# Two-layer trunk: gated linear attention, then differential attention, in split precision

A Trainium2 kernel in Tile, and a series of changes to it. Each change is traced through the code, then its result is given.

The kernel takes 16 meta rows and 512 input rows of width 1024 through a gated linear attention layer with 4 heads and a differential attention layer with 8 heads. fp32 operands of the large matmuls are cut into a high and a low F32R part, and three products are summed in PSUM. A prologue squares, scales and transposes the rows block by block, leaving part of the residual in `hT` and the normalised input in `xh` and `xl`. `Weaver` holds projection generators and issues their steps between the steps of the main stream, while `Weights` loads and splits weights ahead of use. The PE runs in program order throughout, Activation and DVE do so in the prologue, and otherwise data dependencies and tag slots order the work.

## The inputs

The reference program's inputs, by name, type and shape:

~~~text
x: float32 [1, 512, 1024]
meta: float32 [16, 1024]
g_norm: float32 [2, 1024]
gla_w_in: float32 [1, 1024, 6160]
gla_w_gate_up: float32 [1, 16, 1024]
gla_b_gate: float32 [1, 1024]
gla_gnorm: float32 [1, 2048]
gla_w_out: float32 [1, 2048, 1024]
diff_w_in: float32 [1, 1024, 8192]
diff_lam: float32 [1, 4, 128]
diff_gnorm: float32 [1, 256]
diff_w_out: float32 [1, 2048, 1024]
rel_bias: float32 [32, 8]
g_final: float32 [1024]
~~~

## The kernel

This version passes the check below. Parts that the changes do not touch are left out, as marked.

~~~python
import math
from collections import deque
from contextlib import ExitStack
import numpy as np
import concourse.bass as bass
import concourse.tile as tile
from concourse import mybir
from concourse._compat import with_exitstack
F32 = mybir.dt.float32
F32R = mybir.dt.float32r
I32 = mybir.dt.int32
AF = mybir.ActivationFunctionType
ALU = mybir.AluOpType
AX = mybir.AxisListType
PSUM = bass.MemoryType.PSUM
P = 128
D = 1024
NM = 16
M3 = 96
NR = 512
L = NM + NR
DI = 2048
KT = D // P
HT = L // 2
G_HEADS, G_HK, G_HV = 4, 256, 512
D_HEADS = 8
RANK = 16
EPS = 1e-6
LAM_INIT = 0.8 - 0.6 * math.exp(-0.3)
NEG = -1.0e30
DECAY_LIMIT = -60.0
NBUCK = 32
TLEN = 656
MASKS = ("diag", 1, 2, 4, 8, 16, 32, 64)
def shape_constants():
    ident = np.eye(P, dtype=np.float32)
    j, i = np.arange(P)[:, None], np.arange(P)[None, :]
    tri = (j <= i).astype(np.float32)
    levels = [ident]
    for s in MASKS[1:]:
        same = (j // (2 * s)) == (i // (2 * s))
        levels.append((same & (j % (2 * s) < s) & (i % (2 * s) >= s)).astype(np.float32))
    short = np.zeros((32, NM + 2), np.float32)
    g = np.arange(32)
# ... lines 45 to 48 left out
    for t in range(TLEN):
# ... lines 50 to 54 left out
        else:
            large = 16 + int(math.log(n / 16.0) / math.log(8.0) * 16 + 1e-9)
            hot[min(large, NBUCK - 1), t] = 1.0
    return {"ident": ident, "tri": tri, "levels": np.stack(levels), "hot": hot, "short": short}
class Weaver:
    def __init__(self):
        self.queue, self.late, self.left = deque(), [], 0.0
    def add(self, gen, us=0.0):
        self.queue.append(gen)
        self.left += us
        return gen
    def defer(self, us, fn):
        self.late.append([us, fn])
    def spent(self, us):
        for d in self.late:
            d[0] -= us
        while self.late and self.late[0][0] <= 0:
            self.late.pop(0)[1]()
    def fill(self, us):
        while us > 0 and self.queue:
            try:
                c = next(self.queue[0])
            except StopIteration:
                self.queue.popleft()
                continue
            us -= c
            self.left -= c
            self.spent(c)
    def finish(self, gen=None):
        while self.queue and (gen is None or gen in self.queue):
            self.fill(0.1)
    def settle(self):
        while self.late:
            if self.queue:
                self.fill(0.1)
            else:
                self.late.pop(0)[1]()
class Weights:
    def __init__(self, load, split):
        self.load, self.split = load, split
        self.todo, self.raws, self.ready = deque(), deque(), deque()
    def want(self, key, subs):
        for i, sub in enumerate(subs):
            self.todo.append((key if i == 0 else None, sub))
    def preload(self):
        self.raws.append(self.load(*self.todo[0][0]))
    def ahead(self):
        if self.todo:
            key, sub = self.todo.popleft()
            if key is not None:
                self.raw = self.raws.popleft() if self.raws else self.load(*key)
                nxt = next((k for k, _ in self.todo if k is not None), None)
                if nxt is not None:
                    self.raws.append(self.load(*nxt))
            self.ready.append(self.split(self.raw, *sub))
    def take(self):
        if not self.ready:
            self.ahead()
        w = self.ready.popleft()
        if not self.ready:
            self.ahead()
        return w
@with_exitstack
def trunk(ctx, tc, x, meta, g_norm, gla_w_in, gla_w_gate_up, gla_b_gate, gla_gnorm, gla_w_out,
# ... lines 119 to 121 left out
    act, dve, pe, pool, sp = nc.scalar, nc.vector, nc.tensor, nc.gpsimd, nc.sync
    ctx.enter_context(tc.manual_schedule(engines={mybir.EngineType.PE}))
    x = x[0]
    g_w_in, g_w_up, g_b, g_gn, g_w_out = (
        gla_w_in[0], gla_w_gate_up[0], gla_b_gate, gla_gnorm[0], gla_w_out[0])
    d_w_in, d_lam, d_gn, d_w_out = diff_w_in[0], diff_lam[0], diff_gnorm[0], diff_w_out[0]
    cp = ctx.enter_context(tc.tile_pool(name="cp", bufs=1))
    wp = ctx.enter_context(tc.tile_pool(name="wp", bufs=2))
    dp = ctx.enter_context(tc.tile_pool(name="dp", bufs=2, space=bass.MemoryType.DRAM))
    pp_pool = ctx.enter_context(tc.tile_pool(name="pp", bufs=2, space=PSUM))
    ps_pool = ctx.enter_context(tc.tile_pool(name="ps", bufs=4, space=PSUM))
    xp = ctx.enter_context(tc.tile_pool(name="xp", bufs=1))
    kp = ctx.enter_context(tc.tile_pool(name="kp", bufs=1))
    uid = [0]
    def T(p, shape, dt, tag, **kw):
        uid[0] += 1
        return p.tile(shape, dt, tag=tag, name=f"{tag}_{uid[0]}", **kw)
    def pp_tile():
        return T(pp_pool, [P, 2, 512], F32, "pp")
    def ps_tile():
        return T(ps_pool, [P, 512], F32, "ps")
    def h2(t):
        return t.rearrange("p (a b) -> p a b", a=2)
    def split(hi, lo, src, scale=None):
        if scale is None:
            act.activation(hi, src, AF.Copy)
            dve.tensor_tensor(lo, src, hi.bitcast(F32), op=ALU.subtract)
        else:
            act.activation(hi, src, AF.Copy, scale=scale)
            dve.scalar_tensor_tensor(lo, src, scale, hi.bitcast(F32), op0=ALU.mult, op1=ALU.subtract)
    def load_w(w, r0, nk, c0):
        ncol = 2048 // nk
        t = T(wp, [P, nk, ncol], F32, "raw")
        sp.dma_start(t, w[r0:r0 + nk * P, c0:c0 + ncol].rearrange("(k p) c -> p k c", p=P))
        return t
    def split_w(raw, ca, into=None):
        nk, ncol = raw.shape[1], raw.shape[2] // 2
        wh, wl = into() if into else [T(wp, [P, nk, ncol], F32R, tag) for tag in ("wh", "wl")]
        for ks in (slice(0, nk // 2), slice(nk // 2, nk)):
            split(wh[:, ks, :], wl[:, ks, :], raw[:, ks, ca:ca + ncol])
        return wh, wl
    W = Weaver()
    ws = Weights(load_w, split_w)
    def mm3(ps, a, b, first=True, last=True):
        pairs = ((a[0], b[0]), (a[0], b[1]), (a[1], b[0]))
        for n, (l, r) in enumerate(pairs):
            pe.matmul(ps, l, r, start=first and n == 0, stop=last and n == 2)
    def split3(dst, src, lo, scale=None):
        kw = {} if scale is None else {"scale": scale}
        hi = dst[:32].bitcast(F32)
        act.activation(dst[:32], src, AF.Copy, **kw)
        act.activation(dst[96 - lo:128 - lo], src, AF.Copy, **kw)
        if scale is None:
            dve.tensor_tensor(dst[lo:lo + 32], src, hi, op=ALU.subtract)
        else:
            dve.scalar_tensor_tensor(dst[lo:lo + 32], src, scale, hi, op0=ALU.mult, op1=ALU.subtract)
    def project(w, xs, n0, nn, banks, ks=range(KT)):
        (wh, wl), (xh, xl) = w, xs
        nk = wh.shape[1]
        for k in ks:
            for n, (a, b) in enumerate(((wh, xh), (wh, xl), (wl, xh))):
                for i, bank in enumerate(banks):
                    pe.matmul(bank, a[:, k, :], b[:, k, n0 + i * nn:n0 + (i + 1) * nn],
                              start=k == 0 and n == 0, stop=k == nk - 1 and n == 2)
            yield 3 * len(banks) * max(nn / 2400.0, 0.107)
    def run(gen):
        for _ in gen:
            pass
    def rstd_of(dst, ss, n, np_=P):
        dve.tensor_scalar(dst, ss, 1.0 / n, EPS, op0=ALU.mult, op1=ALU.add)
        pool.tensor_tensor(dst, dst, mhalf[:np_, :dst.shape[1]], op=ALU.pow)
    BLK = [(0, NM)] + [(NM + P * b, P) for b in range(4)]
    class Head:
        pass
    xh = T(xp, [P, KT, L], F32R, "xh")
    xl = T(xp, [P, KT, L], F32R, "xl")
    xs = (xh, xl)
    b_all = T(kp, [P, KT, L], F32, "keep")
    gctx = ctx.enter_context(ExitStack())
    hp = gctx.enter_context(tc.tile_pool(name="hp", bufs=1))
    hT = T(hp, [P, KT, L], F32, "hT")
    gp = gctx.enter_context(tc.tile_pool(name="gp", bufs=1))
    tp = gctx.enter_context(tc.tile_pool(name="tp", bufs=5))
    def tmp():
        return T(tp, [P, L], F32, "t")
    ones = cp.tile([P, P], F32, name="ones")
    dve.memset(ones, 1.0)
    one1 = ones[:, 0:1]
    mhalf = cp.tile([P, 8], F32, name="mhalf")
    dve.memset(mhalf, -0.5)
    warm = ps_tile()
    def warm_up(n):
        for _ in range(n):
            pe.matmul(warm[:, :P], ones, ones, start=True, stop=True)
    warm_up(10)
    ident = cp.tile([P, P], F32, name="ident")
    sp.dma_start(ident, c_ident)
    xt = []
    grows = T(gp, [16, P], F32, "vm0")
    for b, tag in enumerate(("S", "qs", "ks", "qsh", "qsl")):
        t0, n = BLK[b]
        t = T(gp, [P, D], F32, tag)
        sp.dma_start(t[:n], meta if b == 0 else x[(b - 1) * P:b * P])
        xt.append(t)
        if b == 2:
            sp.dma_start(grows, g_norm.rearrange("l (k p) -> (l k) p", p=P))
    glr_raw = T(gp, [P, KT, RANK], F32, "a0")
    sp.dma_start(glr_raw, g_w_in[:, 6144:6160].rearrange("(k p) c -> p k c", p=P))
    def want_cols(w, cols):
        for c in cols:
            ws.want((w, 0, KT, c), [(0,), (P,)])
    want_cols(g_w_in, [2048, 2048 + 256])
    ws.preload()
    wup = T(gp, [P, D], F32, "S1")
    dve.memset(wup, 0.0)
    for r in (0, 32, 64):
        sp.dma_start(wup[r:r + RANK], g_w_up)
    for r in (16, 80):
        sp.dma_start(wup[r:r + 1], g_b)
    tri = cp.tile([P, P], F32, name="tri")
    sp.dma_start(tri, c_tri)
    short = cp.tile([32, NM + 2], F32, name="short")
    sp.dma_start(short, c_short)
    gn_sb = cp.tile([P, 16], F32, name="gn_sb")
    sp.dma_start(gn_sb, g_gn.rearrange("(k p) -> p k", p=P))
    dg_sb = cp.tile([P, 2], F32, name="dg_sb")
    sp.dma_start(dg_sb, d_gn.rearrange("(k p) -> p k", p=P))
    act.preload_act_table_set("natural_log_exp_and_others")
    glr = [T(gp, [P, KT, 96], F32R, tag) for tag in ("kd", "kdt0")]
    for t in glr:
        dve.memset(t.bitcast(F32), 0.0)
    gs = T(gp, [P, L], F32R, "a1")
    dve.memset(gs.bitcast(F32), 1.0)
    yt = [T(gp, [P, 4, L], F32, f"y{i}") for i in range(2)]
    xm0 = T(gp, [P, D], F32, "S0")
    sums0 = T(gp, [P, 10], F32, "sums0")
    raws = {}
    def squares(b):
        sq = T(gp, [P, D], F32, "z")
        n = BLK[b][1]
        act.activation(sq[:n], xt[b][:n], AF.Square, accum_out=sums0[:n, b:b + 1])
    def factor(b):
        n = BLK[b][1]
        rstd_of(sums0[:n, 5 + b:6 + b], sums0[:n, b:b + 1], D, n)
    def scaled(b, halves=range(2)):
        n = BLK[b][1]
        for i in halves:
            o = yt[i][:, b - 1, :512] if b else xm0[:NM, i * 512:(i + 1) * 512]
            dve.tensor_scalar(o, xt[b][:n, i * 512:(i + 1) * 512], sums0[:n, 5 + b:6 + b], None, op0=ALU.mult)
    def raw_turn(b):
        n = BLK[b][1]
        raws[b] = [ps_tile().rearrange("p (k c) -> p k c", k=4) for _ in range(2)]
        for i, pt in enumerate(raws[b]):
            for k in range(4):
                pe.transpose(pt[:, k, :n], xt[b][:n, (4 * i + k) * P:(4 * i + k + 1) * P], ident[:n, :n])
    def raw_copy(b, i, eng):
        t0, n = BLK[b]
        o, pt = hT[:, 4 * i:4 * i + 4, t0:t0 + n], raws[b][i][:, :, :n]
        if eng is act:
            act.activation(o, pt, AF.Copy)
        else:
            dve.tensor_copy(o, pt)
    def turned(b, ks):
        for k in ks:
            pe.transpose(pts[k][:, (b - 1) * P:b * P], yt[k // 4][:, b - 1, k % 4 * P:(k % 4 + 1) * P], ident)
    ordered = ctx.enter_context(ExitStack())
    ordered.enter_context(tc.manual_schedule(engines={mybir.EngineType.Activation, mybir.EngineType.DVE}))
    squares(0)
    factor(0)
    scaled(0)
    raw_turn(1)
    squares(1)
    factor(1)
    pm0 = ps_tile()
    pm = pm0[:, :KT * NM].rearrange("p (k m) -> p k m", k=KT)
    for k in range(KT):
        pe.transpose(pm[:, k, :], xm0[:NM, k * P:(k + 1) * P], ident[:NM, :NM])
    raw_copy(1, 0, dve)
    squares(2)
    scaled(1)
    factor(2)
    raw_copy(1, 1, act)
    pq = [pp_tile() for _ in range(2)]
    pts = [pq[k // 2][:, k % 2, :] for k in range(4)]
    turned(1, range(4))
    raw_turn(2)
    squares(3)
    scaled(2)
    factor(3)
    pe.transpose(pm0[:, KT * NM:KT * NM + 16], grows, ident[:16, :16])
    turned(2, range(4))
    warm_up(3)
    scaled(3)
    turned(3, range(4))
    squares(4)
    factor(4)
    g_sb = cp.tile([P, 2, KT], F32, name="g_sb")
    dve.tensor_copy(g_sb, pm0[:, KT * NM:KT * NM + 16].rearrange("p (l k) -> p l k", l=2))
    xm = tmp()[:, :KT * NM].rearrange("p (k m) -> p k m", k=KT)
    dve.tensor_tensor(xm, pm, g_sb[:, 0, :].unsqueeze(2).to_broadcast([P, KT, NM]), op=ALU.mult)
    for c in (0, 32, 64):
        split(glr[0][:, :, c:c + RANK], glr[1][:, :, c:c + RANK], glr_raw)
    raw_copy(2, 0, act)
    raw_copy(2, 1, act)
    warm_up(3)
    scaled(4)
    turned(4, range(4))
    split(xh[:, :, :NM], xl[:, :, :NM], xm)
    for k in range(KT):
        if k >= 4:
            pts.append(ps_tile())
            for b in range(1, 5):
                turned(b, [k])
        split(xh[:, k, NM:], xl[:, k, NM:], pts[k], scale=g_sb[:, 0, k:k + 1])
        if k == 2:
            ws.ahead()
    def proj_full(done, xs=xs):
        w = ws.take()
        pp = pp_tile()
        yield from project(w, xs, 0, HT, [pp[:, 0, :HT], pp[:, 1, :HT]])
        done(pp[:, :, :HT])
    def q_gla_qk(hd, s):
        c = 256 * hd
        want_cols(g_w_in, [c, 1024 + c])
        def gen():
            s.qs = T(gp, [P, 2, L], F32, "qs")
            s.ks = T(gp, [P, 2, L], F32, "ks")
            for dst, sc, sign in ((s.qs, 1.0 / 16.0, 1.0), (s.ks, 1.0, -1.0)):
                for i in range(2):
                    e = tmp()
                    src = b_all[:, 2 * hd + i, :]
                    if sign < 0:
                        dve.tensor_scalar(e, src, DECAY_LIMIT, None, op0=ALU.max)
                        src = e
                    act.activation(e, src, AF.Exp, scale=sign)
                    def done(pp):
                        dve.scalar_tensor_tensor(h2(dst[:, i, :]), pp, sc, h2(e), op0=ALU.mult, op1=ALU.mult)
                    yield from proj_full(done)
        return W.add(gen())
    def to_tokens(vt, blocks, c0, one=True):
        if one:
            pq = pp_tile()
            pt, pm = pq[:, 0, :], pq[:32, 1, :P]
        else:
            pt, pm = ps_tile(), ps_tile()[:32, :P]
        pe.transpose(pm, vt[:, c0:c0 + 32], ident)
        for b, (t0, n) in enumerate(blocks[1:]):
            pe.transpose(pt[:, b * P:(b + 1) * P], vt[:, t0:t0 + n], ident)
        return pt, pm
    def q_gla_v(hd, s):
        if hd:
            want_cols(g_w_in, [2048 + 512 * hd, 2048 + 512 * hd + 256])
        def gen():
            s.vm = T(gp, [M3, 512], F32R, "vm0")
            s.v = [T(gp, [P, 4, 512], F32R, f"v{i}") for i in range(2)]
            for m in range(4):
                def done(pp, m=m):
                    vt = tmp()
                    if hd:
                        act.activation(h2(vt), pp, AF.Copy)
                    else:
                        dve.tensor_copy(h2(vt), pp)
                    def post():
                        pt, pm = to_tokens(vt, BLK, 0, hd == 0)
                        cs = slice(m * P, (m + 1) * P)
                        split(s.v[0][:, :, cs], s.v[1][:, :, cs], pt.rearrange("p (b c) -> p b c", b=4))
                        split3(s.vm[:, cs], pm, 32, short[:, NM:NM + 1])
                    W.defer(1.4, post)
                yield from proj_full(done)
        return W.add(gen())
    def gla_gate(hd, s, m, src):
        e, zg = tmp(), tmp()
        act.activation(h2(e), src, AF.Tanh, scale=0.5)
        act.activation(h2(zg), src, AF.Copy, scale=gn_sb[:, 4 * hd + m:4 * hd + m + 1])
        dve.scalar_tensor_tensor(s.z[:, m, :], e, 1.0, zg, op0=ALU.add, op1=ALU.mult)
    def q_gla_z(hd, s, half, raw=False):
        want_cols(g_w_in, [4096 + 512 * hd + 256 * half])
        def gen():
            if half == 0:
                s.z = T(gp, [P, 4, L], F32, "z")
            for m in (2 * half, 2 * half + 1):
                def done(pp, m=m):
                    if raw:
                        dve.tensor_copy(h2(s.z[:, m, :]), pp)
                    else:
                        gla_gate(hd, s, m, pp)
                yield from proj_full(done)
        return W.add(gen())
    def q_gla_out(hd, s, sink=None):
        for i in range(2):
            ws.want((g_w_out, 512 * hd, 4, 512 * i), [(0,), (256,)])
        def gen():
            for c in range(4):
                wh, wl = ws.take()
                for mm in range(2):
                    m = 2 * c + mm
                    pp = pp_tile()
                    for k in range(4):
                        for n, (a, yy) in enumerate(((wh, s.y[0]), (wh, s.y[1]), (wl, s.y[0]))):
                            for i in range(2):
                                pe.matmul(pp[:, i, :HT], a[:, k, mm * P:(mm + 1) * P], yy[k][:, i * HT:(i + 1) * HT],
                                          start=k == 0 and n == 0, stop=k == 3 and n == 2)
                        yield 0.68
                    dve.tensor_tensor(h2(hT[:, m, :]), h2(hT[:, m, :]), pp[:, :, :HT], op=ALU.add)
                    if sink is not None:
                        sink(m)
        return W.add(gen())
    heads = [Head() for _ in range(G_HEADS)]
    q_gla_v(0, heads[0])
    q_gla_z(0, heads[0], 0, raw=True)
    pg = pp_tile()
    for k, _ in enumerate(project(glr, xs, 0, HT, [pg[:96, 0, :HT], pg[:96, 1, :HT]])):
        if k >= 3:
            W.fill(0.6)
    gh = T(gp, [P, L], F32R, "a0")
    act.activation(h2(gs[0:RANK]), pg[0:RANK, :, :HT], AF.Copy)
    dve.tensor_copy(h2(gs[64:64 + RANK]), pg[64:64 + RANK, :, :HT])
    act.activation(h2(gh[32:32 + RANK]), pg[32:32 + RANK, :, :HT], AF.Copy)
    dve.tensor_tensor(h2(gs[32:32 + RANK]), pg[32:32 + RANK, :, :HT], h2(gh[32:32 + RANK]).bitcast(F32), op=ALU.subtract)
    ordered.close()
    wur = T(gp, [P, D], F32R, "kdt1")
    act.activation(wur, wup, AF.Copy)
    dve.tensor_tensor(wur[64:96], wup[64:96], wur[64:96].bitcast(F32), op=ALU.subtract)
    tri16 = cp.tile([P, P], F32R, name="tri16")
    dve.tensor_scalar(tri16, tri, 1.0 / 16.0, None, op0=ALU.mult)
    for b in (0, 3, 4):
        raw_turn(b)
        raw_copy(b, 0, dve)
        raw_copy(b, 1, act)
    lgs = {}
    def decay_u(b):
        t0, n = BLK[b]
        e = T(gp, [P, D], F32, ("qs", "ks")[b % 2])
        lh = T(gp, [P, D], F32R, ("qsh", "S", "y0")[b % 3])
        ll = T(gp, [P, D], F32R, ("qsl", "S0", "y1")[b % 3])
        pus = [ps_tile() for _ in range(2)]
        for i, pu in enumerate(pus):
            pe.matmul(pu[:n], gs[:, t0:t0 + n], wur[:, 512 * i:512 * (i + 1)], start=True, stop=True)
            act.activation(e[:n, 512 * i:512 * (i + 1)], pu[:n], AF.Abs)
        act.activation(e[:n], e[:n], AF.Exp, scale=-1.0)
        act.activation(e[:n], e[:n], AF.Ln, bias=one1[:n])
        for i, pu in enumerate(pus):
            ei = e[:n, 512 * i:512 * (i + 1)]
            dve.scalar_tensor_tensor(ei, pu[:n], 0.0, ei, op0=ALU.min, op1=ALU.subtract)
        split(lh[:n], ll[:n], e[:n])
        lgs[b] = lh, ll
    def decay_sum(b):
        t0, n = BLK[b]
        lh, ll = lgs.pop(b)
        for i in range(2):
            pb = ps_tile().rearrange("p (k c) -> p k c", k=4)
            for k in range(4):
                cs = slice((4 * i + k) * P, (4 * i + k + 1) * P)
                pe.matmul(pb[:, k, :n], lh[:n, cs], tri16[:n, :n], start=True, stop=False)
                pe.matmul(pb[:, k, :n], ll[:n, cs], tri16[:n, :n], start=False, stop=True)
            dve.tensor_copy(b_all[:, 4 * i:4 * i + 4, t0:t0 + n], pb[:, :, :n])
    for b, us in enumerate((2.4, 4, 2.2, 2.2, 2.2, 0, 0)):
        if b < 5:
            decay_u(b)
            W.fill(us)
        if b >= 2:
            decay_sum(b - 2)
            W.fill((0, 0, 2.2, 2.2, 2.2, 3.5, 0)[b])
    eL = T(hp, [P, KT, 5], F32, "eL")
    act.activation(eL, b_all[:, :, NM - 1::P], AF.Exp)
    fl = T(hp, [P, 2], F32, "fl")
    dve.tensor_scalar(gn_sb, gn_sb, 0.5, None, op0=ALU.mult)
    dve.tensor_reduce(fl[:, 0:1], b_all[:, :, NM - 1::P], axis=AX.XY, op=ALU.min)
    dve.tensor_scalar(fl[:, 1:2], fl[:, 0:1], DECAY_LIMIT, None, op0=ALU.is_lt)
    W.fill(2.0)
    pf = ps_tile()
    pe.matmul(pf[0:1, 0:1], fl[:, 1:2], one1, start=True, stop=True)
    fi = T(hp, [1, 1], I32, "fi")
    dve.tensor_copy(fi, pf[0:1, 0:1])
    bdr = T(dp, [D_HEADS, TLEN], F32, "bdr")
    lam = cp.tile([P, 1], F32, name="lam")
    dgs = cp.tile([P, 2], F32, name="dgs")
    def second_layer_setup():
        tab = T(cp, [NBUCK + 1, D_HEADS], F32, "tab")
        dve.memset(tab, NEG)
        sp.dma_start(tab[:NBUCK], rel_bias)
        n = TLEN // 2
        hots = [tmp(), tmp()]
        for i in range(2):
            sp.dma_start(hots[i][:NBUCK + 1, :n], c_hot[:, i * n:(i + 1) * n])
        W.fill(4.0)
        for i in range(2):
            hot, bsb = hots[i], tmp()
            ps = ps_tile()
            pe.matmul(ps[:D_HEADS, :n], tab, hot[:NBUCK + 1, :n], start=True, stop=True)
            dve.tensor_copy(bsb[:D_HEADS, :n], ps[:D_HEADS, :n])
            sp.dma_start(bdr[:, i * n:(i + 1) * n], bsb[:D_HEADS, :n])
        lamb, lt = tmp()[:, :4 * P].rearrange("p (a b) -> p a b", a=4), tmp()[:, :2 * P].rearrange("p (a b) -> p a b", a=2)
        sp.dma_start(lamb, d_lam.partition_broadcast(P))
        dve.tensor_tensor(lt, lamb[:, 0::2, :], lamb[:, 1::2, :], op=ALU.mult)
        lam2 = T(cp, [P, 2], F32, "lam2")
        dve.tensor_reduce(lam2, lt, axis=AX.X, op=ALU.add)
        act.activation(lam2, lam2, AF.Exp)
        dve.tensor_tensor(lam, lam2[:, 0:1], lam2[:, 1:2], op=ALU.subtract)
        dve.tensor_scalar(lam, lam, LAM_INIT, None, op0=ALU.add)
        dve.tensor_scalar(dgs, dg_sb, 0.5 * (1.0 - LAM_INIT), None, op0=ALU.mult)
    def steep_scores(hd, s):
        qk = T(gp, [P, 2, L], F32, "qsh")
        acc = tmp()
        dve.memset(acc, 0.0)
        for i in range(2):
            bt = b_all[:, 2 * hd + i, :]
            for which in range(2):
                c = 1024 * which + 256 * hd + i * P
                raw = T(gp, [P, KT, P], F32, "S")
                sp.dma_start(raw, g_w_in[:, c:c + P].rearrange("(k p) c -> p k c", p=P))
                wt = [T(gp, [P, KT, P], F32R, f"S{j}") for j in range(2)]
                split(wt[0], wt[1], raw)
                pt = [ps_tile()[:, :HT] for _ in range(2)]
                run(project(wt, xs, 0, HT, pt))
                for j in range(2):
                    dve.tensor_scalar(qk[:, which, j * HT:(j + 1) * HT], pt[j], 1.0 / 16.0 if which == 0 else 1.0, None, op0=ALU.mult)
            e = tmp()
            for t0, n in BLK[:4]:
                dve.tensor_tensor(e[:, t0:t0 + n], bt[:, t0:t0 + n],
                                  bt[:, t0 + n - 1:t0 + n].to_broadcast([P, n]), op=ALU.subtract)
            act.activation(e[:, :400], e[:, :400], AF.Exp, scale=-1.0)
            dve.tensor_tensor(s.kd[:, i, :], qk[:, 1, :400], e[:, :400], op=ALU.mult)
            for lv, half in enumerate(MASKS):
                mk = T(tp, [P, P], F32, "mk", bufs=1)
                sp.dma_start(mk, c_levels[lv])
                for t0, n, nb in ((0, NM, 1), (NM, NR, 4)):
                    if half == "diag":
                        qe, ke = qk[:, 0, t0:t0 + n], qk[:, 1, t0:t0 + n]
                    else:
                        if 2 * half > n:
                            continue
                        g = 2 * half
                        e, ket = tmp(), tmp()
                        bv = bt[:, t0:t0 + n].rearrange("p (a g) -> p a g", g=g)
                        dve.tensor_tensor(e[:, :n].rearrange("p (a g) -> p a g", g=g), bv,
                                          bv[:, :, half - 1:half].to_broadcast([P, n // g, g]), op=ALU.subtract)
                        act.activation(e[:, :n], e[:, :n], AF.Abs)
                        act.activation(e[:, :n], e[:, :n], AF.Exp, scale=-1.0)
                        dve.tensor_tensor(ket[:, :n], qk[:, 1, t0:t0 + n], e[:, :n], op=ALU.mult)
                        dve.tensor_tensor(e[:, :n], qk[:, 0, t0:t0 + n], e[:, :n], op=ALU.mult)
                        qe, ke = e[:, :n], ket[:, :n]
                    ps = ps_tile()
                    c = n // nb
                    for b in range(nb):
                        pe.matmul(ps[:c, b * c:(b + 1) * c], ke[:, b * c:(b + 1) * c], qe[:, b * c:(b + 1) * c],
                                  start=True, stop=True)
                    r = tmp()
                    dve.tensor_tensor(r[:c, :n].rearrange("p (b c) -> p b c", b=nb),
                                      ps[:c, :n].rearrange("p (b c) -> p b c", b=nb),
                                      mk[:c, :c].unsqueeze(1).to_broadcast([c, nb, c]), op=ALU.mult)
                    dve.tensor_tensor(acc[:c, t0:t0 + n], acc[:c, t0:t0 + n], r[:c, :n], op=ALU.add)
        split(s.a[0], s.a[1], acc[:, NM:])
        pm = ps_tile()[:32, :NM]
        pe.matmul(pm, ident[:NM, :32], acc[:NM, :NM], start=True, stop=True)
        split3(s.am, pm, 64)
    def gla_scores(hd, s):
        s.a = [T(gp, [P, NR], F32R, f"a{i}") for i in range(2)]
        s.kd = T(gp, [P, 2, 400], F32, "kd")
        for i in range(2):
            dve.tensor_scalar(s.kd[:, i, :NM], s.ks[:, i, :NM], eL[:, 2 * hd + i, 0:1], None, op0=ALU.mult)
            dve.tensor_tensor(s.kd[:, i, NM:].rearrange("p (b c) -> p b c", b=3),
                              s.ks[:, i, NM:400].rearrange("p (b c) -> p b c", b=3),
                              eL[:, 2 * hd + i, 1:4].unsqueeze(2).to_broadcast([P, 3, P]), op=ALU.mult)
        s.am = T(gp, [M3, NM], F32R, "am")
        pm = ps_tile()[:32, :NM]
        for i in range(2):
            pe.matmul(pm, s.ks[:, i, :32], s.qs[:, i, :NM], start=i == 0, stop=i == 1)
        r = tmp()
        dve.tensor_tensor(r[:32, :NM], pm, short[:, :NM], op=ALU.mult)
        split3(s.am, r[:32, :NM], 64)
        ps = ps_tile()
        for b in range(4):
            cs = slice(NM + b * P, NM + (b + 1) * P)
            for i in range(2):
                pe.matmul(ps[:, b * P:(b + 1) * P], s.ks[:, i, cs], s.qs[:, i, cs], start=i == 0, stop=i == 1)
        r = tmp()[:, :NR]
        dve.tensor_tensor(r.rearrange("p (b c) -> p b c", b=4), ps.rearrange("p (b c) -> p b c", b=4),
                          tri.unsqueeze(1).to_broadcast([P, 4, P]), op=ALU.mult)
        split(s.a[0], s.a[1], r)
    def gla_ready(hd, s):
        s.q2 = [T(gp, [P, 2, L], F32R, t) for t in ("qsh", "qsl")]
        for i in range(2):
            split(s.q2[0][:, i, :], s.q2[1][:, i, :], s.qs[:, i, :])
        s.k2 = [T(gp, [P, 3, 256], F32R, f"kdt{i}") for i in range(2)]
        s.km = T(gp, [M3, 256], F32R, "km")
        s.an = T(gp, [M3, P], F32R, "an")
        km, pa = tmp(), ps_tile()[:32, :P]
        for i in range(2):
            pe.matmul(pa, s.kd[:, i, :32], s.qs[:, i, NM:NM + P], start=i == 0, stop=i == 1)
            dve.tensor_scalar(km[:, i * 32:(i + 1) * 32], s.kd[:, i, :32], eL[:, 2 * hd + i, 1:2], None, op0=ALU.mult)
        split3(s.an, pa, 64)
        W.fill(2.0)
        for i in range(2):
            pt, pm = ps_tile(), ps_tile()[:32, :P]
            cs = slice(i * P, (i + 1) * P)
            pe.transpose(pm, km[:, i * 32:(i + 1) * 32], ident)
            for b, (t0, n) in enumerate(BLK[1:4]):
                pe.transpose(pt[:, b * P:(b + 1) * P], s.kd[:, i, t0:t0 + n], ident)
            split3(s.km[:, cs], pm, 64)
            split(s.k2[0][:, :, cs], s.k2[1][:, :, cs], pt[:, :384].rearrange("p (b c) -> p b c", b=3))
    def gla_blocks(hd, s, fill, last):
        s.y = None
        S = T(gp, [P, 2, 512], F32, "S")
        def val(b):
            return [t[:, b - 1, :] for t in s.v]
        def update(b):
            t0, n = BLK[b]
            for i in range(2):
                pS = ps_tile()
                cs = slice(i * P, (i + 1) * P)
                mm3(pS, [t[:, b - 1, cs] for t in s.k2], val(b), True, b > 1)
                if b == 1:
                    pe.matmul(pS, s.km[:, cs], s.vm, start=False, stop=True)
                    dve.tensor_copy(S[:, i, :], pS)
                else:
                    dve.scalar_tensor_tensor(S[:, i, :], S[:, i, :], eL[:, 2 * hd + i, b:b + 1], pS,
                                             op0=ALU.mult, op1=ALU.add)
        def state():
            s.S = [T(gp, [P, 2, 512], F32R, f"S{i}") for i in range(2)]
            for i in range(2):
                split(s.S[0][:, i, :], s.S[1][:, i, :], S[:, i, :])
# ... lines 644 to 660 left out
        def take_y():
            if not last:
                y = [T(gp, [P, 4, L], F32R, f"y{i}") for i in range(2)]
                return [[t[:, m, :] for m in range(4)] for t in y], [(0, 4, y[0], y[1])]
            qk = [T(gp, [P, 2, L], F32R, tag) for tag in ("qs", "ks")]
            hi = [qk[m // 2][:, m % 2:m % 2 + 1, :] for m in range(4)]
            lo = [T(gp, [P, 1, L], F32R, "kd"), T(tp, [P, 1, L], F32R, "t"),
                  T(gp, [P, 1, L], F32R, "vm0"), T(gp, [P, 1, L], F32R, "vm1")]
            return [[t[:, 0, :] for t in hi], [t[:, 0, :] for t in lo]], [(m, m + 1, hi[m], lo[m]) for m in range(4)]
        def rows(b, on):
            t0, n = BLK[b]
            if b == 0:
                s.y, s.groups = take_y()
            pt = ps_tile()
            for m in range(4):
                pe.transpose(pt[:, m * n:(m + 1) * n], on[:n, m * P:(m + 1) * P], ident[:n, :n])
            y = tmp()[:, :512].rearrange("p (m c) -> p m c", m=4)
            dve.tensor_tensor(y[:, :, :n], pt[:, :4 * n].rearrange("p (m c) -> p m c", m=4),
                              s.z[:, :, t0:t0 + n], op=ALU.mult)
            for m0, m1, hi, lo in s.groups:
                split(hi[:, :, t0:t0 + n], lo[:, :, t0:t0 + n], y[:, m0:m1, :n])
# ... lines 682 to 756 left out
    def want_diff(c):
        ws.want((d_w_in, 0, KT, c), [(0,), (P,)])
# ... lines 759 to 769 left out
    ep = ctx.enter_context(tc.tile_pool(name="ep", bufs=2))
    gfin = T(ep, [P, D], F32, "gfin", bufs=1)
    sp.dma_start(gfin, g_final.partition_broadcast(P))
    def bias_tile(hd):
        t = T(ep, [P, L], F32, "T")
        row = bdr[hd:hd + 1, :]
        src = bass.AP(row.tensor, row.offset, [[1, P], [1, L]])
        sp.dma_start(t, src)
        return t
# ... lines 779 to 798 left out
    def bias_tile(hd):
        t = T(ep, [P, L], F32, "T")
        row = bdr[hd:hd + 1, :]
        src = bass.AP(row.tensor, row.offset, [[1, P], [1, L]])
        sp.dma_start(t, src)
        return t
    RBLK = [(NR, NM)] + [(NR - P * (j + 1), P) for j in range(4)]
    def proj_real(done):
        pp = pp_tile()
        for i in range(2):
            yield from project(ws.take(), xs2, NM, NR, [pp[:, i, :]])
        done(pp)
    def gate(s, pp):
        zt = T(ep, [P, 2, NR], F32, "zt", bufs=1)
        dve.tensor_tensor(zt, pp, rb[:, NM:].unsqueeze(1).to_broadcast([P, 2, NR]), op=ALU.mult)
        s.z = T(ep, [P, 2, NR], F32, "z")
        act.activation(s.z, zt, AF.Tanh, scale=0.5)
        for m in range(2):
            act.activation(zt[:, m, :], zt[:, m, :], AF.Copy, scale=dgs[:, m:m + 1])
        dve.scalar_tensor_tensor(s.z, s.z, 1.0, zt, op0=ALU.add, op1=ALU.mult)
    def q_diff_z(hd, s):
        want_diff(3 * DI + 256 * hd)
        return W.add(proj_real(lambda pp: gate(s, pp)), 10.4)
# ... lines 822 to 830 left out
                def done(pp, m=m):
                    vt = T(ep, [P, L], F32, "t", bufs=3)
                    dve.tensor_tensor(h2(vt[:, ::-1]), pp, h2(rb), op=ALU.mult)
                    def post():
                        pt, pm = to_tokens(vt, RBLK, L - 32)
                        cs = slice(m * P, (m + 1) * P)
                        split3(s.vm[:, cs], pm, 32, short[:, NM + 1:NM + 2])
                        split(s.v[0][:, :, cs], s.v[1][:, :, cs], pt.rearrange("p (b c) -> p b c", b=4))
                    W.defer(1.4, post)
# ... lines 840 to 843 left out
                def done(pp, i=i):
                    kt = T(ep, [P, L], F32, "t", bufs=3)
                    dve.tensor_tensor(h2(kt[:, ::-1]), pp, h2(rb), op=ALU.mult)
                    split(s.k[0][:, i, :], s.k[1][:, i, :], kt)
                yield from proj_full(done, xs2)
            def done_q(pp):
                s.q = [T(ep, [P, 2, NR], F32R, f"q{i}", bufs=1) for i in range(2)]
                split(s.q[0], s.q[1], pp)
            yield from proj_real(done_q)
        return W.add(gen(), 32.0)
    def diff_steps(hd, s, ys):
# ... lines 855 to 877 left out
        def turn(r):
            b, a = r.b, r.p[0]
            pt, pm = ps_tile(), ps_tile()
            for j in range(b + 1):
                pe.transpose(pt[:, j * P:(j + 1) * P], a[:, j * P:(j + 1) * P], ident)
            pe.transpose(pm[:32, :P], a[:, r.nk - 32:r.nk], ident)
            r.am = T(ep, [M3, P], F32R, "am")
            r.aT = [T(ep, [P, 512], F32R, f"aT{i}") for i in range(2)]
            w = (b + 1) * P
            split(r.aT[0][:, :w], r.aT[1][:, :w], pt[:, :w])
            split3(r.am, pm[:32, :P], 64)
        def values(r):
            b = r.b
            po = ps_tile()[:, :256]
            for j in range(b + 1):
                mm3(po, [r.aT[i][:, j * P:(j + 1) * P] for i in range(2)],
                    [s.v[i][:, b - j, :] for i in range(2)], j == 0, False)
            pe.matmul(po, r.am, s.vm, start=False, stop=True)
            r.on = T(ep, [P, 256], F32, "on")
            act.activation(r.on, po, AF.Square, accum_out=r.st[:, 6:7])
            rstd_of(r.st[:, 7:8], r.st[:, 6:7], 256)
            act.activation(r.on, po, AF.Copy, scale=r.st[:, 7:8])
        def rows(r):
            pt = ps_tile()
            for m in range(2):
                pe.transpose(pt[:, m * P:(m + 1) * P], r.on[:, m * P:(m + 1) * P], ident)
            y = T(ep, [P, 2, P], F32, "yt")
            cs = slice(r.ta, r.ta + P)
            dve.tensor_tensor(y, pt[:, :256].rearrange("p (m c) -> p m c", m=2), s.z[:, :, cs], op=ALU.mult)
            split(ys[0][:, :, cs], ys[1][:, :, cs], y)
        R = {}
        def A(b):
            R[b] = scores(b)
        return A, lambda b: turn(R[b]), lambda b: values(R[b]), lambda b: rows(R[b])
    def want_last(hd):
        t = []
        def into(c):
            if not t:
                t.extend(T(xp, [P, 4, D], F32R, tag) for tag in ("xh", "xl"))
            return [u[:, :, c:c + 256] for u in t]
        for i in range(2):
            ws.want((d_w_out, 256 * hd, 4, 512 * i), [(c, lambda c=512 * i + c: into(c)) for c in (0, 256)])
        return t
# ... lines 921 to 923 left out
        def gen():
            for c in range(4):
                wh, wl = ws.take()
                pp = pp_tile().rearrange("p a (b c) -> p (a b) c", b=2)
                for b in range(4):
                    for k in range(4):
                        y = [t[:, k % 2, b * P:(b + 1) * P] for t in yp[k // 2]]
                        mm3(pp[:, b, :], y, [wh[:, k, :], wl[:, k, :]], k == 0, k == 3)
                    yield 1.3
                hc = hacc[:, :, 256 * c:256 * (c + 1)]
                dve.tensor_tensor(hc, hc, pp, op=ALU.add)
# ... lines 935 to 960 left out
        def finish(i, cs):
            hc = hacc[:, b, cs]
            dve.tensor_tensor(hc, hc, ps[i], op=ALU.add)
            act.activation(o[:, cs], hc, AF.Square, accum_out=st[:, i:i + 1])
            if b == 0:
                dve.tensor_tensor(hg[:, cs], hc, gfin[:, cs], op=ALU.mult)
# ... lines 967 to 1026 left out
_INS = ["x", "meta", "g_norm", "gla_w_in", "gla_w_gate_up", "gla_b_gate", "gla_gnorm", "gla_w_out",
        "diff_w_in", "diff_lam", "diff_gnorm", "diff_w_out", "rel_bias", "g_final"]
def build(shapes):
    import concourse.bacc as bacc
    nc = bacc.Bacc("TRN2", target_bir_lowering=False, num_devices=1)
    args = [nc.dram_tensor(f"in_{n}_dram", shp, F32, kind="ExternalInput").ap() for n, shp in shapes]
    args.append(nc.dram_tensor("out_0_dram", (1, NR, D), F32, kind="ExternalOutput").ap())
    with tile.TileContext(nc) as tc:
        trunk(tc, *args)
    return nc
def arrays_of(inputs):
    arrays = {n: np.ascontiguousarray(inputs[n]) for n in _INS}
    arrays.update(shape_constants())
    return arrays
def kernel(**inputs):
    from concourse.bass_utils import run_bass_kernel_spmd
    arrays = arrays_of(inputs)
    nc = build([(n, a.shape) for n, a in arrays.items()])
    r = run_bass_kernel_spmd(nc, [{f"in_{n}_dram": a for n, a in arrays.items()}], core_ids=[0])
    return r.results[0]["out_0_dram"]
~~~

## The check

Each version is built for the chip and then run in the instruction-level simulator with its race detector on. The run must end, and the outputs must be finite and agree with the reference within bounds. A version can fail by a data race (a PSUM bank conflict among them), a semaphore race, a deadlock, NaN or inf, wrong values, a read of memory that it has not written, or a refusal by the build. The simulator fills memory that was never written with NaN and refuses most reads of bytes that still belong to an earlier tile. Tile gives a tile its slot at its first write; tiles of one tag take their slots in the order in which the code first writes them, while other ready work may be reordered; a deadlock over slots is found when the kernel is built.

## Change 1, to the kernel above

~~~diff
--- before.py
+++ after.py
@@ -263,9 +263,9 @@
     def factor(b):
         n = BLK[b][1]
         rstd_of(sums0[:n, 5 + b:6 + b], sums0[:n, b:b + 1], D, n)
-    def scaled(b, halves=range(2)):
+    def scaled(b):
         n = BLK[b][1]
-        for i in halves:
+        for i in range(2):
             o = yt[i][:, b - 1, :512] if b else xm0[:NM, i * 512:(i + 1) * 512]
             dve.tensor_scalar(o, xt[b][:n, i * 512:(i + 1) * 512], sums0[:n, 5 + b:6 + b], None, op0=ALU.mult)
     def raw_turn(b):
@@ -431,7 +431,7 @@
     q_gla_z(0, heads[0], 0, raw=True)
     pg = pp_tile()
     for k, _ in enumerate(project(glr, xs, 0, HT, [pg[:96, 0, :HT], pg[:96, 1, :HT]])):
-        if k >= 3:
+        if k >= 4:
             W.fill(0.6)
     gh = T(gp, [P, L], F32R, "a0")
     act.activation(h2(gs[0:RANK]), pg[0:RANK, :, :HT], AF.Copy)
~~~

The change drops the `halves` parameter of `scaled` and starts the `W.fill(0.6)` calls inside the `glr` projection one step later, at `k >= 4`. Two things are to be checked: whether every call of `scaled` needs both halves and passes only `b`, and whether the shifted order of queued work still lets each `pp`, `ps` and `t` tile obtain a slot.

`scaled` is called five times, `scaled(0)` to `scaled(4)`, each with one argument. For block 0 the transposes of `xm0[:NM, k * P:(k + 1) * P]` read all 1024 columns, which is two pieces of 512. For the other blocks `turned` reads `yt[k // 4]` for `k` from 0 to 7, again both halves. `range(2)` was the default, so the same instructions are issued.

`project` yields 3 · 2 · 0.11 = 0.66 per step, so one `W.fill(0.6)` runs one step. The fills at `k` = 4 to 7 run four of the eight steps of the first value projection, on weights that `ws.ahead()` split at `k == 2`. `done` is not reached there, so no `vt` exists yet. The two `pp` slots hold `pg` and this projection, and the reads of `pg` need none of its four remaining steps.

Later, `done` copies each projection into `vt`. Three steps on, `post` takes the freed `pp` slot, because `hd == 0`, and its splits release it for the next projection. One `vt` of five `t` slots is live, and these tiles take no `ps` slot.

Verdict: it passes the check.

Result: the version passed the check.

## Change 2, to the kernel above

~~~diff
--- before.py
+++ after.py
@@ -444,7 +444,7 @@
     dve.tensor_tensor(wur[64:96], wup[64:96], wur[64:96].bitcast(F32), op=ALU.subtract)
     tri16 = cp.tile([P, P], F32R, name="tri16")
     dve.tensor_scalar(tri16, tri, 1.0 / 16.0, None, op0=ALU.mult)
-    for b in (0, 3, 4):
+    for b in (3, 4):
         raw_turn(b)
         raw_copy(b, 0, dve)
         raw_copy(b, 1, act)
~~~

The change takes block 0 out of the loop that calls `raw_turn` and `raw_copy` after the gate projection, leaving blocks 3 and 4. Two things are to be checked: whether the tile `xt[0]` under tag `S` is released before `decay_u(1)` writes its `lh` there, and whether `hT[:, :, :NM]` is written before `q_gla_out` adds to it.

`xt[0]` has tag `S` in `gp`, with one slot. Its readers are now `squares(0)` on Activation and `scaled(0)` on DVE, both at the head of the prologue. `decay_u(1)` takes `("qsh", "S", "y0")[1]` for `lh`, and neither earlier reader waits for anything that `decay_u` makes. The slot is free in time, so the first place holds.

`raw_copy` writes `hT[:, 4 * i:4 * i + 4, t0:t0 + n]` with `t0, n = BLK[b]`. The prologue calls it for blocks 1 and 2, columns 16 to 271, and the loop now calls it for blocks 3 and 4, columns 272 to 527. `BLK[0]` is `(0, NM)`, columns 0 to 15, and the removed iteration was what copied them.

`q_gla_out` then runs `dve.tensor_tensor(h2(hT[:, m, :]), h2(hT[:, m, :]), pp[:, :, :HT], op=ALU.add)` over all 528 columns. Its first add, at `m` = 0, reads 16 columns of `hT` per partition that nothing has filled. The meta rows' residual is missing there.

Verdict: it reads memory that it has not written, or goes out of bounds.

Result: the version read memory that it had not written, or went out of bounds.

~~~text
RuntimeError: Attempt to read data for sbuf tensor hT_4_83 (id: 9) accessed memory that's partially uninitialized
~~~

## Change 3, to the kernel above

~~~diff
--- before.py
+++ after.py
@@ -157,8 +157,7 @@
     def split_w(raw, ca, into=None):
         nk, ncol = raw.shape[1], raw.shape[2] // 2
         wh, wl = into() if into else [T(wp, [P, nk, ncol], F32R, tag) for tag in ("wh", "wl")]
-        for ks in (slice(0, nk // 2), slice(nk // 2, nk)):
-            split(wh[:, ks, :], wl[:, ks, :], raw[:, ks, ca:ca + ncol])
+        split(wh, wl, raw[:, :, ca:ca + ncol])
         return wh, wl
     W = Weaver()
     ws = Weights(load_w, split_w)
~~~

The change makes `split_w` convert its half of a raw weight tile's columns with one `split` call in place of two calls over halves of the `nk` axis. Two things are to be checked: whether the single call covers the same elements of `wh`, `wl` and `raw` for each `nk`, and whether `split` accepts both whole tiles and the slices that `into()` returns as `hi` and `lo`.

`load_w` makes `raw` as `[P, nk, 2048 // nk]`, and `split_w` takes `ncol` as half of its last dimension. For `nk` = 8 that is 128 columns, and the old slices were 0 to 3 and 4 to 7. For `nk` = 4 it is 256 columns, with slices 0 to 1 and 2 to 3. Both pairs tile the axis without gap or overlap, so the single call covers the same 1024 elements per partition of `wh`, `wl` and `raw`.

`split` uses `hi` as an Activation output and as `hi.bitcast(F32)`, and `lo` as a DVE output. Whole tiles already go this way in `split(s.q[0], s.q[1], pp)`, and slices in `split(xh[:, :, :NM], xl[:, :, :NM], xm)`; `into()` returns slices `u[:, :, c:c + 256]` of the same three dimensions.

DVE reads `raw` and `wh`, both in SBUF from partition 0, the same quadrant, as the Trainium skill ("VectorE: DVE Perf Modes") asks. The subtraction still follows the Activation copy it reads, and a matmul on `a[:, k, :]` waits for the write of `wh` or `wl` that it reads. Each tag's tiles and slots are unchanged in number.

Verdict: it passes the check.

Result: the version passed the check.

## Change 4, to the kernel above

~~~diff
--- before.py
+++ after.py
@@ -284,57 +284,55 @@
     def turned(b, ks):
         for k in ks:
             pe.transpose(pts[k][:, (b - 1) * P:b * P], yt[k // 4][:, b - 1, k % 4 * P:(k % 4 + 1) * P], ident)
-    ordered = ctx.enter_context(ExitStack())
-    ordered.enter_context(tc.manual_schedule(engines={mybir.EngineType.Activation, mybir.EngineType.DVE}))
-    squares(0)
-    factor(0)
-    scaled(0)
-    raw_turn(1)
-    squares(1)
-    factor(1)
-    pm0 = ps_tile()
-    pm = pm0[:, :KT * NM].rearrange("p (k m) -> p k m", k=KT)
-    for k in range(KT):
-        pe.transpose(pm[:, k, :], xm0[:NM, k * P:(k + 1) * P], ident[:NM, :NM])
-    raw_copy(1, 0, dve)
-    squares(2)
-    scaled(1)
-    factor(2)
-    raw_copy(1, 1, act)
-    pq = [pp_tile() for _ in range(2)]
-    pts = [pq[k // 2][:, k % 2, :] for k in range(4)]
-    turned(1, range(4))
-    raw_turn(2)
-    squares(3)
-    scaled(2)
-    factor(3)
-    pe.transpose(pm0[:, KT * NM:KT * NM + 16], grows, ident[:16, :16])
-    turned(2, range(4))
-    warm_up(3)
-    scaled(3)
-    turned(3, range(4))
-    squares(4)
-    factor(4)
-    g_sb = cp.tile([P, 2, KT], F32, name="g_sb")
-    dve.tensor_copy(g_sb, pm0[:, KT * NM:KT * NM + 16].rearrange("p (l k) -> p l k", l=2))
-    xm = tmp()[:, :KT * NM].rearrange("p (k m) -> p k m", k=KT)
-    dve.tensor_tensor(xm, pm, g_sb[:, 0, :].unsqueeze(2).to_broadcast([P, KT, NM]), op=ALU.mult)
-    for c in (0, 32, 64):
-        split(glr[0][:, :, c:c + RANK], glr[1][:, :, c:c + RANK], glr_raw)
-    raw_copy(2, 0, act)
-    raw_copy(2, 1, act)
-    warm_up(3)
-    scaled(4)
-    turned(4, range(4))
-    split(xh[:, :, :NM], xl[:, :, :NM], xm)
-    for k in range(KT):
-        if k >= 4:
-            pts.append(ps_tile())
-            for b in range(1, 5):
-                turned(b, [k])
-        split(xh[:, k, NM:], xl[:, k, NM:], pts[k], scale=g_sb[:, 0, k:k + 1])
-        if k == 2:
-            ws.ahead()
+    with tc.manual_schedule(engines={mybir.EngineType.Activation, mybir.EngineType.DVE}):
+        squares(0)
+        factor(0)
+        scaled(0)
+        raw_turn(1)
+        squares(1)
+        factor(1)
+        pm = ps_tile()[:, :KT * NM].rearrange("p (k m) -> p k m", k=KT)
+        for k in range(KT):
+            pe.transpose(pm[:, k, :], xm0[:NM, k * P:(k + 1) * P], ident[:NM, :NM])
+        raw_copy(1, 0, dve)
+        squares(2)
+        scaled(1)
+        factor(2)
+        raw_copy(1, 1, act)
+        pq = [pp_tile() for _ in range(2)]
+        pts = [pq[k // 2][:, k % 2, :] for k in range(4)]
+        turned(1, range(4))
+        raw_turn(2)
+        squares(3)
+        scaled(2)
+        factor(3)
+        turned(2, range(4))
+        warm_up(3)
+        scaled(3)
+        turned(3, range(4))
+        squares(4)
+        factor(4)
+        pt = ps_tile()
+        pe.transpose(pt[:, :16], grows, ident[:16, :16])
+        g_sb = cp.tile([P, 2, KT], F32, name="g_sb")
+        dve.tensor_copy(g_sb, pt[:, :16].rearrange("p (l k) -> p l k", l=2))
+        xm = tmp()[:, :KT * NM].rearrange("p (k m) -> p k m", k=KT)
+        dve.tensor_tensor(xm, pm, g_sb[:, 0, :].unsqueeze(2).to_broadcast([P, KT, NM]), op=ALU.mult)
+        raw_copy(2, 0, act)
+        raw_copy(2, 1, act)
+        warm_up(3)
+        scaled(4)
+        turned(4, range(4))
+        split(xh[:, :, :NM], xl[:, :, :NM], xm)
+        for k in range(KT):
+            if k >= 4:
+                pts.append(ps_tile())
+                for b in range(1, 5):
+                    turned(b, [k])
+            split(xh[:, k, NM:], xl[:, k, NM:], pts[k], scale=g_sb[:, 0, k:k + 1])
+            if k == 1:
+                for c in (0, 32, 64):
+                    split(glr[0][:, :, c:c + RANK], glr[1][:, :, c:c + RANK], glr_raw)
     def proj_full(done, xs=xs):
         w = ws.take()
         pp = pp_tile()
@@ -429,16 +427,16 @@
     heads = [Head() for _ in range(G_HEADS)]
     q_gla_v(0, heads[0])
     q_gla_z(0, heads[0], 0, raw=True)
-    pg = pp_tile()
-    for k, _ in enumerate(project(glr, xs, 0, HT, [pg[:96, 0, :HT], pg[:96, 1, :HT]])):
-        if k >= 3:
-            W.fill(0.6)
-    gh = T(gp, [P, L], F32R, "a0")
-    act.activation(h2(gs[0:RANK]), pg[0:RANK, :, :HT], AF.Copy)
-    dve.tensor_copy(h2(gs[64:64 + RANK]), pg[64:64 + RANK, :, :HT])
-    act.activation(h2(gh[32:32 + RANK]), pg[32:32 + RANK, :, :HT], AF.Copy)
-    dve.tensor_tensor(h2(gs[32:32 + RANK]), pg[32:32 + RANK, :, :HT], h2(gh[32:32 + RANK]).bitcast(F32), op=ALU.subtract)
-    ordered.close()
+    with tc.manual_schedule(engines={mybir.EngineType.Activation, mybir.EngineType.DVE}):
+        pg = pp_tile()
+        for k, _ in enumerate(project(glr, xs, 0, HT, [pg[:96, 0, :HT], pg[:96, 1, :HT]])):
+            if k >= 4:
+                W.fill(0.6)
+        gh = T(gp, [P, L], F32R, "a0")
+        act.activation(h2(gs[0:RANK]), pg[0:RANK, :, :HT], AF.Copy)
+        dve.tensor_copy(h2(gs[64:64 + RANK]), pg[64:64 + RANK, :, :HT])
+        act.activation(h2(gh[32:32 + RANK]), pg[32:32 + RANK, :, :HT], AF.Copy)
+        dve.tensor_tensor(h2(gs[32:32 + RANK]), pg[32:32 + RANK, :, :HT], h2(gh[32:32 + RANK]).bitcast(F32), op=ALU.subtract)
     wur = T(gp, [P, D], F32R, "kdt1")
     act.activation(wur, wup, AF.Copy)
     dve.tensor_tensor(wur[64:96], wup[64:96], wur[64:96].bitcast(F32), op=ALU.subtract)
~~~

The change replaces `ordered` with two `with tc.manual_schedule` blocks, gives the `grows` transpose its own `ps` tile, moves the `glr` splits, starts fills later and drops the early `ws.ahead()`. Two things are to be checked: whether `pt` can obtain a `ps` slot while `warm`, `pm` and `raws[2]` are live, and whether `ws.take` still supplies split weights before their first matmul.

The `ps` pool has four slots, first written in the order `warm`, two for `raws[1]`, `pm`, two for `raws[2]`, `pt`. The copies of block 1 free the two that `raws[2]` takes. At `pt`, `warm` still has a `warm_up(3)` behind it on PE, and `pm` is read by `xm`, which needs `g_sb` and so `pt`. `raws[2]` needs neither: `raw_turn(2)` precedes `pt` on PE, and Activation goes from `squares(4)` to `raw_copy(2, 0, act)` without reading `pt`. That copy frees the slot. The four later `pts` tiles use the slots of `raws[2][1]`, `warm`, `pm` and `pt`.

At the first `W.fill(0.6)`, `ready` is empty. `take` therefore calls `ahead`, which pops the preloaded `raw` and issues its split before `project` issues a matmul; a second `ahead` splits the other half. In the second block these splits precede the `pg` copies on Activation and DVE, and need nothing of `pg`, and three of the four steps they feed precede the end of `pg` on PE while the fourth follows it, so no wait points backwards. The `glr` splits at `k == 1` come before `project(glr, ...)`. Four steps of 0.66 leave `pg` and one projection in the two `pp` slots.

Verdict: it passes the check.

Result: the version passed the check.
